# A change to a kernel

A Trainium2 kernel in Tile. Each change is traced through the code before it is run; then its result is given, and at the end why.

## The inputs

From the reference program:

~~~python
D_MODEL = 1024
BATCH = 1
SEQ = 512
DEPTH = 2
GLA_HEADS = 4
GLA_DK = 64
GLA_DV = 128
GLA_RANK = 16
GLA_TAU = 16.0
GLA_CHUNK = 64
DIFF_HEADS = 4
DIFF_DH = 64
DIFF_DV = 2 * DIFF_DH
Q_BLOCK = 128
REL_BUCKETS = 32
REL_MAX_DIST = 128
N_GROUPS = 4
EXPERTS_PER_GROUP = 8
N_EXPERTS = N_GROUPS * EXPERTS_PER_GROUP
TOP_K = 2
D_EXPERT = D_MODEL // 2
RMS_EPS = 1e-6
GLA_QK_W = GLA_HEADS * GLA_DK
GLA_V_W = GLA_HEADS * GLA_DV
DIFF_QK_W = DIFF_HEADS * 2 * DIFF_DH
DIFF_V_W = DIFF_HEADS * DIFF_DV
IN_SPLITS = (GLA_QK_W, GLA_QK_W, GLA_V_W, GLA_V_W, GLA_RANK, GLA_RANK,
             DIFF_QK_W, DIFF_QK_W, DIFF_V_W, D_MODEL, D_MODEL)
D_IN = GLA_QK_W * 2 + GLA_V_W * 2 + GLA_RANK * 2 + DIFF_QK_W * 2 + DIFF_V_W + D_MODEL * 2
HEAD_DIM = 64
D_MIX = D_MODEL
N_Q_HEADS = 8
N_KV_HEADS = 2
GQA_GROUP = N_Q_HEADS // N_KV_HEADS
ATTN_W = N_Q_HEADS * HEAD_DIM
KV_W = N_KV_HEADS * HEAD_DIM
N_SG_HEADS = 4
SG_W = N_SG_HEADS * HEAD_DIM
SG_CHUNK = 128
N_CONV_GROUPS = 4
def setup_inputs(seed=0):
    out = dict(first_inputs(seed))
    for name, value in second_inputs(seed + 1).items():
        if name != "x":
            out[name + "_2"] = value
    return out
def setup_inputs(seed=0):
    import zlib
    import numpy as np
    out = dict(_drawn_inputs(seed))
    spreads = {}
    factors = {'gla_b_up': 4.742,
     'gla_norm_g': 3.679,
     'diff_qnorm_g': 7.592,
     'diff_knorm_g': 8.0,
     'diff_lambda': 5.028,
     'diff_subnorm_g': 3.385,
     'b_router_group': 8.0,
     'b_router_expert': 5.876,
     'norm1_g_2': 3.873,
     'q_norm_g_2': 8.0,
     'k_norm_g_2': 8.0,
     'sg_norm_g_2': 8.0,
     'norm2_g_2': 5.01}
    for name, (base, spread) in spreads.items():
        noise = np.random.default_rng([zlib.crc32(name.encode()), seed]).standard_normal(out[name].shape)
        drawn = base * np.exp(spread * noise) if base else spread * noise
        out[name] = __import__('jax').numpy.asarray(drawn.astype(out[name].dtype))
    for name, factor in factors.items():
        out[name] = (out[name] * factor).astype(out[name].dtype)
    return out
~~~

## The kernel

This version passes the check below. Parts that the changes do not touch are left out, as marked.

~~~python
import math
from contextlib import ExitStack
import numpy as np
import concourse.bass as bass
import concourse.tile as tile
from concourse import mybir
from concourse.bass import ds
F32 = mybir.dt.float32
F32R = mybir.dt.float32r
BF = mybir.dt.bfloat16
I32 = mybir.dt.int32
U32 = mybir.dt.uint32
AF = mybir.ActivationFunctionType
OP = mybir.AluOpType
AX = mybir.AxisListType
PSUM = bass.MemoryType.PSUM
DRAM = bass.MemoryType.DRAM
S = 512
D = 1024
NT = 4
KD = 8
# ... lines 22 to 57 left out
    rows = np.arange(S) // 64
# ... lines 59 to 75 left out
class K:
    def __init__(s, nc, tc, a):
        s.nc, s.tc, s.a = nc, tc, a
        s.es = ExitStack()
        s.nload, s.rings, s.todo, s.bank = 0, [], [], s.mm
    def pool(s, name, bufs=1, es=None, **kw):
        return (es or s.es).enter_context(s.tc.tile_pool(name=name, bufs=bufs, reuse_waits=REUSE, **kw))
    def setup(s):
        nc, a = s.nc, s.a
        s.const = s.pool("const")
        s.small = s.pool("small", bufs=2)
        s.ring = s.pool("ring", bufs=RING)
        s.rings = [(s.ring, RING)]
        s.ps = s.pool("ps", space=PSUM)
        s.dram = s.pool("dram", space=DRAM)
        s.cols = s.const.tile([128, NCOLS], F32, name="cols")
        nc.gpsimd.dma_start(s.cols, a["cols"])
        s.xside = "left"
# ... lines 94 to 97 left out
        s.ident = s.const.tile([128, 128], F32, name="ident")
        s.nhalf = s.const.tile([128, 8], F32, name="nhalf")
        nc.vector.memset(s.nhalf, -0.5)
        s.smask = s.const.tile([128, 512], BF, name="smask")
        nc.vector.memset(s.smask, 1.0)
# ... lines 103 to 110 stand in the diff
        nc.scalar.activation(s.cact, s.col("c", 0, 8), AF.Silu)
        with ExitStack() as es:
            p0 = s.pool("setup", es=es, side="right")
            it = p0.tile([128, 128], I32, name="it")
# ... lines 115 to 119 left out
            for d in range(2):
# ... lines 121 to 123 left out
                nc.gpsimd.affine_select(f, f, pattern=[[1 if d == 0 else -1, 128]], base=0 if d == 0 else -1,
                                        channel_multiplier=-1 if d == 0 else 1, compare_op=OP.is_ge, fill=0.0)
# ... lines 126 to 130 left out
                s.mask.append(m)
        for j in range(4):
            s.todo.append((0, j))
        s.fill(4)
# ... lines 135 to 149 stand in the diff
    def new_x(s):
        s.x = s.pool("xp", es=s.xes, side=s.xside).tile([128, NT, D], F32, name="x")
    def load_x(s, src):
        for t in range(NT):
            s.nc.scalar.dma_start(s.x[:, t], src[t * 128:t * 128 + 128])
    def keep_x(s):
# ... lines 156 to 164 stand in the diff
        c = COLS[name] + i
        return s.cols[:, c:c + n]
    def acc(s, i):
        return s.ps.tile([128, 512], F32, name=f"acc{i}")
    def mm(s):
        return s.ps.tile([128, 512], F32, name="mm", bufs=2)
    def tr(s):
        return s.ps.tile([128, 512], F32, name="tr", bufs=2)
    def slot(s):
        pools = [p for p, n in s.rings for _ in range(n)]
        s.nload += 1
        return pools[s.nload % len(pools)].tile([128, 4096], F32, name="w")
    def load(s, *srcs):
        w = s.slot()
        o, v = 0, []
        for src in srcs:
            _, k, n = src.shape
            t = w[:, o:o + k * n].rearrange("p (k n) -> p k n", k=k)
            s.nc.sync.dma_start(t, src)
            v.append(t)
            o += k * n
        return v if len(v) > 1 else v[0]
    def split(s, w, new):
        _, k, n = w.shape
        t = new()
        hi = t[:, :k * n].rearrange("p (k n) -> p k n", k=k)
        lo = t[:, 1024:1024 + k * n].rearrange("p (k n) -> p k n", k=k)
# ... lines 192 to 195 left out
        mm = s.nc.tensor.matmul
        mm(out, lhsT=l[0], rhs=r[0], start=first, stop=False)
        mm(out, lhsT=l[0], rhs=r[1], start=False, stop=False)
        mm(out, lhsT=l[1], rhs=r[0], start=False, stop=last)
    def proj_tm(s, w, h, new, each=None, by_token=False):
        _, nk, n = w.shape
        u = min(nk, 1024 // n)
        units = [(k, min(k + u, nk)) for k in range(0, nk, u)]
        ps = {}
        def part(t, ku, ke, hi, lo):
            if t not in ps:
                ps[t] = s.acc(t)
            for k in range(ku, ke):
                tk = slice(t * 128, t * 128 + 128)
                s.mm3(ps[t][:, :n], (h[0](k)[:, tk], h[1](k)[:, tk]), (hi[:, k - ku], lo[:, k - ku]), k == 0, k == nk - 1)
            if ke == nk:
                each(t, ps[t])
        if by_token:
            ws = [s.split(w[:, ku:ke], new) for ku, ke in units]
            for t in range(NT):
                for (ku, ke), (hi, lo) in zip(units, ws):
                    part(t, ku, ke, hi, lo)
        else:
            for ku, ke in units:
                hi, lo = s.split(w[:, ku:ke], new)
                for t in range(NT):
                    part(t, ku, ke, hi, lo)
    def proj_fm(s, w, h, new, out):
        _, nk, m = w.shape
        hi, lo = s.split(w, new)
        for k in range(nk):
            s.mm3(out[:m], (hi[:, k], lo[:, k]), (h[0](k), h[1](k)), k == 0, k == nk - 1)
        return out
    def rstd(s, ss, n, width):
# ... lines 230 to 253 stand in the diff
            s.nc.scalar.copy(hT[0][o], p)
            s.nc.vector.tensor_sub(hT[1][o], p, hT[0][o].bitcast(F32))
        return f
    def put(s, dst, src):
        s.nc.scalar.copy(dst[0], src)
        s.nc.vector.tensor_sub(dst[1], src, dst[0].bitcast(F32))
# ... lines 260 to 262 left out
    def ks(s, hT, k0=0):
        return (lambda k: hT[0][:, k0 + k]), (lambda k: hT[1][:, k0 + k])
    def fill(s, n=1):
        for _ in range(min(n, len(s.todo))):
# ... lines 267 to 282 left out
    def row(s, pool, src, name, **kw):
        t = pool.tile([128, D], F32, name=name, **kw)
        s.nc.gpsimd.dma_start(t, src.to_broadcast([128, D]))
# ... lines 286 to 296 stand in the diff
        win = a["w_in"][l].rearrange("(k p) n -> p k n", p=128)
        lam_init = 0.8 - 0.6 * math.exp(-0.3 * l)
        esA, esH = ExitStack(), ExitStack()
# ... lines 300 to 318 stand in the diff
        nc.gpsimd.dma_start(rows, a["rows1"][l:l + 1].to_broadcast([128, 420]))
        r1 = lambda n: rows[:, ROWS1[n][0]:ROWS1[n][0] + ROWS1[n][1]]
        c["r1"] = r1
        c["wup"] = lp.tile([32, 4, 128], F32, name="wup")
# ... lines 323 to 332 left out
        qcol = lp.tile([128, 4], F32, name="qcol")
# ... lines 334 to 338 left out
        with ExitStack() as es:
            s.gla(c, s.pool("wk", bufs=2, es=es, side=B))
        with ExitStack() as es:
            s.diff(c, s.pool("dp", bufs=2, es=es, side=B))
        s.fill(20)
# ... lines 344 to 359 stand in the diff
        s.fill(2)
        w = s.load(win[:, :, 0:512])
        qs, ks = big4("qs"), big4("ks")
# ... lines 363 to 371 left out
        nc.scalar.activation(eb, eb, AF.Exp, scale=-1.0)
# ... lines 373 to 402 left out
        def gate(t, p):
# ... lines 404 to 406 left out
            nc.gpsimd.tensor_mul(g3, g3, gh[:, None, :].to_broadcast([128, 4, 128]))
        s.proj_tm(s.load(win[:, :, 1024:1536]), h, new, gate)
        AT = []
        for i in range(2):
# ... lines 411 to 417 stand in the diff
                p = s.mm()
                sl = slice(64 * d, 64 * d + 64)
# ... lines 420 to 424 left out
            pt = s.tr()
# ... lines 426 to 460 left out
            ss = s.small.tile([128, 4], F32, name="ss4", bufs=2)
# ... lines 462 to 464 left out
            nc.vector.tensor_mul(o, pv, ss[:, :, None].to_broadcast([128, 4, 128]))
            nc.vector.tensor_mul(o, o, gt[:, :, i * 128:i * 128 + 128])
            for t in range(NT):
                nc.tensor.transpose(po[:, t * 128:t * 128 + 128], o[:, t], s.ident)
# ... lines 469 to 475 stand in the diff
                nc.scalar.activation(sq, pt, AF.Square)
                s3 = sq.rearrange("p (h d) -> p h d", d=64)
                nc.vector.tensor_reduce(ss, s3, axis=AX.X, op=OP.add)
                s.rstd(ss, 8, 64)
# ... lines 480 to 482 left out
                nc.scalar.activation(dst[:, :, t * 128:t * 128 + 128], pt.rearrange("p (h n) -> p h n", h=4), AF.Copy,
                                     scale=col)
# ... lines 485 to 489 left out
        s.proj_tm(s.load(win[:, :, 2592:3104]), h, new, lambda t, p: nc.scalar.copy(dv[:, t], p))
        c["d"] = out + [dv]
    def diff(s, c, dp):
        nc, a, l, win, h = s.nc, s.a, c["l"], c["win"], s.ks(c["hT"])
# ... lines 494 to 500 stand in the diff
        def unit(i, t, po, TB):
            nonlocal n
            e, m = [], s.small.tile([128, 8], F32, name="dm", bufs=4)
            for j in range(2):
                sl = slice(64 * j, 64 * j + 64)
                lg = s.acc(n % 3)
# ... lines 507 to 527 left out
        def finish(i, po):
            o = dp.tile([128, 512], F32, name="wT")
            o3, p3 = o.rearrange("p (t d) -> p t d", t=4), po.rearrange("p (t d) -> p t d", t=4)
            ss = s.small.tile([128, 4], F32, name="ss4", bufs=2)
            nc.scalar.activation(o, po, AF.Square)
            nc.vector.tensor_reduce(ss, o3, axis=AX.X, op=OP.add)
            s.rstd(ss, 4, 128)
# ... lines 535 to 541 stand in the diff
            if m % 2 == 0:
                cm = slice(m * 128, m * 128 + 256)
                W["a"] = s.load(win[:, :, 3104 + m * 128:3360 + m * 128], wa[:, :, cm])
            cj = slice(m % 2 * 128, m % 2 * 128 + 128)
            o = ma[m // 4][:, m % 4]
            nc.scalar.activation(o, s.proj_fm(W["a"][0][:, :, cj], h, c["new"], s.mm()), AF.Tanh, scale=0.5)
            py = s.proj_fm(W["a"][1][:, :, cj], s.ks(c["oa"]), c["new"], s.mm())
# ... lines 549 to 554 left out
        for i in range(4):
# ... lines 556 to 558 left out
            po = s.acc(3)
            for t in range(NT):
# ... lines 561 to 564 left out
                else:
                    gate_b(g // 2)
# ... lines 567 to 583 stand in the diff
            hi, lo = mT[0][m // 4][:, m % 4], mT[1][m // 4][:, m % 4]
            nc.scalar.activation(hi, o, AF.Copy, scale=0.5)
# ... lines 586 to 695 stand in the diff
        nc.vector.tensor_copy(g8[:, :, :4], lg[:, :, :4])
        gm = rp.tile([128, NT, 8], F32, name="gm")
        gi = rp.tile([128, NT, 8], U32, name="gi")
        for t in range(NT):
            nc.vector.max(gm[:, t], g8[:, t])
# ... lines 701 to 712 stand in the diff
        em = rp.tile([128, NT, 8], F32, name="em")
        ei = rp.tile([128, NT, 8], U32, name="ei")
        for t in range(NT):
            nc.vector.max(em[:, t], me[:, t])
# ... lines 717 to 739 stand in the diff
            nc.tensor.matmul(rk[:, b], lhsT=s.tri, rhs=oh[:, b], start=True, stop=b == 0)
            for b2_ in range(b):
                nc.tensor.matmul(rk[:, b], lhsT=s.ones, rhs=oh[:, b2_], start=False, stop=b2_ == b - 1)
# ... lines 743 to 796 stand in the diff
            for j, p in enumerate((pg, pu)):
# ... lines 798 to 810 stand in the diff
            for j in range(2):
# ... lines 812 to 822 stand in the diff
        return G, hi, lo, n
    def combine(s, ys):
        nc = s.nc
        for t in range(NT):
            for j in range(2):
                c = slice(j * 512, j * 512 + 512)
                p = s.mm()
                for i, (G, hi, lo, n) in enumerate(ys):
                    for b, y in enumerate((hi, lo)):
                        nc.tensor.matmul(p, lhsT=G[:n, t * 128:t * 128 + 128], rhs=y[:n, c], start=i + b == 0,
                                         stop=i == len(ys) - 1 and b == 1)
                nc.vector.tensor_add(s.x[:, t, c], s.x[:, t, c], p)
# ... lines 835 to 838 left out
            new = lambda: wsp.tile([128, 2048], F32R, name="ws")
# ... lines 840 to 843 left out
    def second_mixer(s, l, hp, new, es):
        nc, a = s.nc, s.a
        win = a["w_in_2"][l].rearrange("(k p) n -> p k n", p=128)
        hT = s.pair(hp, KD, "hT")
        h = s.ks(hT)
# ... lines 849 to 855 stand in the diff
        tab = {}
        wsT = lp.tile([128, 4, 128], F32, name="wsT")
        with ExitStack() as e2:
            tp = s.pool("tp", es=e2, side="right")
# ... lines 860 to 877 left out
        wk = s.pool("wk", bufs=2, es=es, side="right")
        mT = s.pair(lp, KD, "mT")
# ... lines 880 to 916 left out
        s.proj_tm(w0, h, new, take_q, by_token=True)
        w1 = s.load(win[:, :, 512:768], win[:, :, 1024:1280])
# ... lines 919 to 922 left out
            ss = s.small.tile([128, 1], F32, name="ss", bufs=4)
# ... lines 924 to 927 left out
        w2 = s.load(win[:, :, 1536:2048])
# ... lines 929 to 992 left out
        wo = a["w_out_2"][l].rearrange("(k p) n -> p k n", p=128)
# ... lines 994 to 1000 left out
    def second_ffn(s, l, hp, new, es):
        nc, a = s.nc, s.a
        up = a["ffn_w_up_2"][l].rearrange("(k p) n -> p k n", p=128)
        dn = a["ffn_w_down_2"][l].rearrange("(k p) n -> p k n", p=128)
        hT = s.pair(hp, KD, "hT")
# ... lines 1006 to 1012 stand in the diff
            z = []
            for i, p in enumerate(ps):
# ... lines 1015 to 1024 left out
        for nj in (6, 6, 6, 4):
# ... lines 1026 to 1043 left out
            for c in range(2):
                s.proj_tm(s.load(dn[:, j0:j0 + nj, c * 512:c * 512 + 512]), s.ks(aT), new, s.add_x(c),
                          by_token=c == 1 and nj == 4)
            j0 += nj
    def store(s):
        o = s.a["out"].rearrange("b (t p) d -> p (b t) d", p=128)
        for t in range(NT):
            s.nc.sync.dma_start(o[:, t], s.x[:, t])
# ... lines 1052 to 1058 stand in the diff
    stages = stages or STAGES
    k = K(nc, tc, a)
    with k.es:
# ... lines 1062 to 1064 left out
        if stages[0] in ("M0", "M1"):
            k.todo += [(int(stages[0][1]), j) for j in range(4, 12)]
        k.fill(20)
        for st in stages:
            l = int(st[1])
# ... lines 1070 to 1077 stand in the diff
            if st[0] == "S":
                k.second(l)
        k.store()
        k.xes.close()
# ... lines 1082 to 1099 left out
~~~

## The check

Each version is built for the chip and then run in the instruction-level simulator with its race detector on. The run must end, and the outputs must be finite and agree with the reference within bounds. A version can fail by a data race, a semaphore race, a deadlock, NaN or inf, wrong values, a read of memory that it has not written, or a refusal by the build. The simulator fills memory that was never written with NaN and refuses most reads of bytes that still belong to an earlier tile. Tile gives a tile its slot at its first write; tiles of one tag take their slots in the order in which the code first writes them, while other ready work may be reordered; a deadlock over slots is found when the kernel is built. The race detector takes semaphore waits and drains, with what follows from them, as order. Queue order serves between TensorE's matmuls and transposes, except in the row-tile case below; on another engine it does not order a compute instruction's write after an earlier compute instruction's read, whatever the distance. It also counts as data races, when nothing orders them, two engines on one PSUM bank and 32-partition quadrant, reads included; two matmuls from different row tiles of one tiling mode into one bank and quadrant; and two Pool instructions in which different Q7 cores both read or both write the same 16 partitions, the cores being counted from each operand's start partition. A wait on an engine's compute instruction covers its earlier compute instructions. Most reads of SBUF or PSUM bytes last written under another tensor's name are refused, padding included.

## Change 1, to the kernel above

~~~diff
--- before.py
+++ after.py
@@ -103,8 +103,6 @@
         v = s.smask.rearrange("p (n c) -> p n c", c=64)
         nc.vector.memset(v[0:64, :, 0], 0.0)
         nc.vector.memset(v[64:128, :, 63], 0.0)
-        s.xs2d = s.dram.tile([S, D], F32, name="xs2d")
-        s.tab = s.dram.tile([3072, 2], F32, name="tab")
         s.xkeep = s.dram.tile([S, D], F32, name="xkeep")
         s.modd = s.dram.tile([DEPTH, 6144], F32, name="modd")
         s.cact = s.const.tile([128, KD], F32, name="cact")
@@ -135,15 +133,15 @@
     def bias_setup(s, wk):
         nc, a = s.nc, s.a
         rb = wk.tile([32, 4], F32, name="rb", bufs=1)
-        oh = wk.tile([32, 1024], F32, name="oh", tag="o")
         nc.gpsimd.dma_start(rb, a["rel_bias"])
-        nc.gpsimd.dma_start(oh, a["onehot"])
         s.bvec = s.dram.tile([4, 128, 1024], F32, name="bvec")
-        for h in range(4):
-            for c in range(2):
+        for c in range(2):
+            oh = wk.tile([32, 512], F32, name="oh", tag="o")
+            nc.gpsimd.dma_start(oh, a["onehot"][:, c * 512:c * 512 + 512])
+            for h in range(4):
                 bv = wk.tile([128, 512], F32, name="bv", tag="kend")
                 p = s.mm()
-                nc.tensor.matmul(p, lhsT=rb[:, h:h + 1].to_broadcast([32, 128]), rhs=oh[:, c * 512:c * 512 + 512],
+                nc.tensor.matmul(p, lhsT=rb[:, h:h + 1].to_broadcast([32, 128]), rhs=oh,
                                  start=True, stop=True)
                 nc.vector.tensor_copy(bv, p)
                 nc.gpsimd.dma_start(s.bvec[h, :, c * 512:c * 512 + 512], bv)
@@ -156,9 +154,6 @@
         for t in range(NT):
             s.nc.gpsimd.dma_start(s.xkeep[t * 128:t * 128 + 128], s.x[:, t])
         s.xd = s.xkeep
-    def open_ringb(s):
-        s.res = ExitStack()
-        s.rings.append((s.pool("ringb", bufs=RINGB, es=s.res, side=s.xside), RINGB))
     def other(s, side):
         return "right" if side == "left" else "left"
     def col(s, name, i=0, n=1):
@@ -230,24 +225,23 @@
         s.nc.vector.tensor_scalar(ss, ss, 1.0 / width, EPS, op0=OP.mult, op1=OP.add)
         s.nc.gpsimd.tensor_tensor(ss, ss, s.nhalf[:, :n], op=OP.pow)
         return ss
-    def norm(s, pool, gain, shift, put, rows=None, xbufs=2):
+    def norm(s, t, xs, gain, shift, put):
         nc = s.nc
+        ss = s.small.tile([128, 1], F32, name="ss", bufs=4)
+        nc.scalar.activation(xs, s.x[:, t], AF.Square, accum_out=ss)
+        s.rstd(ss, 1, D)
+        nc.vector.scalar_tensor_tensor(xs, s.x[:, t], ss, gain, op0=OP.mult, op1=OP.mult)
+        if shift is not None:
+            nc.vector.tensor_add(xs, xs, shift)
+        for h in range(2):
+            p = s.tr().rearrange("p (k n) -> p k n", k=4)
+            for k in range(4):
+                c = (4 * h + k) * 128
+                nc.tensor.transpose(p[:, k], xs[:, c:c + 128], s.ident)
+            put(t, h, p)
+    def norms(s, pool, gain, shift, put):
         for t in range(NT):
-            xs = pool.tile([128, D], F32, name="xs", bufs=xbufs)
-            ss = s.small.tile([128, 1], F32, name="ss", bufs=4)
-            nc.scalar.activation(xs, s.x[:, t], AF.Square, accum_out=ss)
-            s.rstd(ss, 1, D)
-            nc.vector.scalar_tensor_tensor(xs, s.x[:, t], ss, gain, op0=OP.mult, op1=OP.mult)
-            if shift is not None:
-                nc.vector.tensor_add(xs, xs, shift)
-            if rows is not None:
-                rows(t, xs)
-            for h in range(2):
-                p = s.tr().rearrange("p (k n) -> p k n", k=4)
-                for k in range(4):
-                    c = (4 * h + k) * 128
-                    nc.tensor.transpose(p[:, k], xs[:, c:c + 128], s.ident)
-                put(t, h, p)
+            s.norm(t, pool.tile([128, D], F32, name="xs", bufs=2), gain, shift, put)
     def put_split(s, hT):
         def f(t, h, p):
             o = (slice(None), slice(4 * h, 4 * h + 4), slice(t * 128, t * 128 + 128))
@@ -286,11 +280,13 @@
         return t
     def mod(s, l, i):
         return s.modd[l:l + 1, i * 1024:i * 1024 + 1024]
-    def mod_rows(s, l, which, g, pool):
-        gain = s.row(pool, s.mod(l, 3 * which + 1), "mgain")
-        base = s.row(pool, g[l:l + 1], "xs", bufs=2)
-        s.nc.vector.scalar_tensor_tensor(gain, gain, 1.0, base, op0=OP.add, op1=OP.mult)
-        return gain, s.row(pool, s.mod(l, 3 * which), "mshift")
+    def mod_rows(s, l, which, g, new):
+        nc = s.nc
+        gain, base, shift = new(), new(), new()
+        for r, src in ((gain, s.mod(l, 3 * which + 1)), (base, g[l:l + 1]), (shift, s.mod(l, 3 * which))):
+            nc.gpsimd.dma_start(r, src.to_broadcast([128, D]))
+        nc.vector.scalar_tensor_tensor(gain, gain, 1.0, base, op0=OP.add, op1=OP.mult)
+        return gain, shift
     def first_mixer(s, l):
         nc, a = s.nc, s.a
         A, B = s.xside, s.other(s.xside)
@@ -300,19 +296,22 @@
         with ExitStack() as es:
             np_ = s.pool("np", es=es, side=A)
             hT = s.pair(s.pool("hp", es=esH, side=B), KD, "hT")
-            gain, shift = s.mod_rows(l, 0, a["norm1_g"], np_)
-            s.norm(np_, gain, shift, s.put_split(hT))
+            gain, shift = s.mod_rows(l, 0, a["norm1_g"], lambda: np_.tile([128, D], F32, name="row", bufs=3))
+            s.norms(np_, gain, shift, s.put_split(hT))
         s.xes.close()
         s.xes = ExitStack()
         s.xside = B
         lp = s.pool("lp", es=esA, side=A)
         wsp = s.pool("wsp", bufs=3, es=esA, side=A)
-        bp = s.pool("bp", es=esA, side=A)
+        bq = s.pool("bq", es=esA, side=A)
+        esB = ExitStack()
+        bp = s.pool("bp", es=esB, side=A)
         v4 = lambda t: t.rearrange("p (a b) -> p a b", a=4)
         c = dict(l=l, win=win, hT=hT, lp=lp,
                  new=lambda: wsp.tile([128, 2048], F32R, name="ws"),
-                 big=lambda name, dt=F32: bp.tile([128, 2048], dt, name=name, tag="big", bufs=NBIG),
-                 big4=lambda name, dt=F32: v4(bp.tile([128, 2048], dt, name=name, tag="big", bufs=NBIG)))
+                 low=lambda name, dt=F32R: bq.tile([128, 2048], dt, name=name, tag="low", bufs=4),
+                 low4=lambda name, dt=F32R: v4(bq.tile([128, 2048], dt, name=name, tag="low", bufs=4)),
+                 big4=lambda name, dt=F32: v4(bp.tile([128, 2048], dt, name=name, tag="big", bufs=7)))
         c["wlr"] = lp.tile([128, KD, 32], F32, name="wlr")
         nc.gpsimd.dma_start(c["wlr"], win[:, :, 1536:1568])
         rows = lp.tile([128, 420], F32, name="rows1")
@@ -344,16 +343,20 @@
         esH.close()
         s.new_x()
         s.load_x(s.xd)
-        s.open_ringb()
-        with ExitStack() as es:
-            s.merge(c, s.row(s.pool("gp", es=es, side=B), s.mod(l, 2), "g1b"))
+        s.mes = ExitStack()
+        rows = s.pool("rows", es=s.mes, side=B)
+        s.mrow = lambda name="mrow": rows.tile([128, D], F32, name=name, tag="row", bufs=4)
+        gb = s.mrow()
+        nc.gpsimd.dma_start(gb, s.mod(l, 2).to_broadcast([128, D]))
+        s.gain, s.shift = s.mod_rows(l, 1, a["norm2_g"], s.mrow)
+        s.merge(c, gb, esB)
         esA.close()
     def gla(s, c, wk):
         nc, a, l, win, big4 = s.nc, s.a, c["l"], c["win"], c["big4"]
         new, h = c["new"], s.ks(c["hT"])
         s.bank = lambda: s.acc(0)
         v = c["v"] = big4("v")
-        s.proj_tm(s.load(win[:, :, 512:1024]), h, lambda: c["big"]("ws0", F32R), by_token=True,
+        s.proj_tm(s.load(win[:, :, 512:1024]), h, lambda: c["low"]("ws0"), by_token=True,
                   each=lambda t, p: nc.scalar.copy(v[:, t], p))
         if not hasattr(s, "bvec"):
             s.bias_setup(wk)
@@ -411,7 +414,7 @@
             t = wk.tile([128, 4, 128], F32, name=f"AT{i}", bufs=1)
             nc.gpsimd.memset(t, 0.0)
             AT.append(t)
-        oa = c["oa"] = big4("oah", F32R), big4("oal", F32R)
+        oa = c["oa"] = c["low4"]("oah"), c["low4"]("oal")
         for i in range(4):
             at = AT[i % 2]
             for d in range(2):
@@ -469,7 +472,7 @@
             s.put((oa[0][:, i], oa[1][:, i]), po)
         out = []
         for i, col in ((0, c["qcol"][:, 0:1]), (1, s.col("kn", l))):
-            dst = big4("dqk")
+            dst = c["low4"]("dqk", F32)
             def head_norm(t, pt, dst=dst, col=col):
                 sq = wk.tile([128, 512], F32, name="kend")
                 ss = s.small.tile([128, 8], F32, name="ssh", bufs=4)
@@ -494,7 +497,7 @@
         dq, dk, dv = c["d"]
         s.bank = s.mm
         qcol = c["qcol"]
-        ob = c["ob"] = c["big4"]("ob")
+        ob = c["ob"] = c["big4"]("obh", F32R), c["big4"]("obl", F32R)
         ma = c["ma"] = [c["big4"]("ma"), c["big4"]("ma")]
         sb = c["sb"] = [c["big4"]("sb"), c["big4"]("sb")]
         n = 0
@@ -535,7 +538,8 @@
             nc.vector.tensor_mul(o3, p3, ss[:, :, None].to_broadcast([128, 4, 128]))
             for t in range(NT):
                 nc.tensor.transpose(po[:, t * 128:t * 128 + 128], o[:, t * 128:t * 128 + 128], s.ident)
-            nc.scalar.activation(ob[:, i], po, AF.Copy, scale=qcol[:, 1:2])
+            nc.scalar.activation(ob[0][:, i], po, AF.Copy, scale=qcol[:, 1:2])
+            nc.vector.scalar_tensor_tensor(ob[1][:, i], po, qcol[:, 1:2], ob[0][:, i].bitcast(F32), op0=OP.mult, op1=OP.subtract)
         wa = a["w_branch_a"][l].rearrange("(k p) n -> p k n", p=128)
         W = {}
         def gate_a(m):
@@ -567,17 +571,13 @@
                 if g % 2:
                     s.fill(1)
             finish(i, po)
-    def merge(s, c, gb):
+    def merge(s, c, gb, esB):
         nc, a, l = s.nc, s.a, c["l"]
-        obh, obl = c["big4"]("obh", F32R), c["big4"]("obl", F32R)
-        for i in range(4):
-            s.put((obh[:, i], obl[:, i]), c["ob"][:, i])
-        mT = [[c["big4"]("mT", F32R) for _ in range(2)] for _ in range(2)]
+        mT = [[c["low4"]("mT") for _ in range(2)] for _ in range(2)]
         wb = a["w_branch_b"][l].rearrange("(k p) n -> p k n", p=128)
-        rings, s.rings = s.rings, s.rings[:1]
         W = s.load(wb)
         for m in range(8):
-            py = s.proj_fm(W[:, :, m * 128:m * 128 + 128], s.ks((obh, obl)), c["new"], s.mm())
+            py = s.proj_fm(W[:, :, m * 128:m * 128 + 128], s.ks(c["ob"]), c["new"], s.mm())
             o = c["sb"][m // 4][:, m % 4]
             nc.vector.scalar_tensor_tensor(o, o, 1.0, py, op0=OP.add, op1=OP.mult)
             nc.vector.tensor_add(o, o, c["ma"][m // 4][:, m % 4])
@@ -586,110 +586,135 @@
             nc.vector.scalar_tensor_tensor(lo, o, 0.5, hi.bitcast(F32), op0=OP.mult, op1=OP.subtract)
         h = tuple((lambda k, z=z: z[k // 4][:, k % 4]) for z in mT)
         wo = a["w_out"][l].rearrange("(k p) n -> p k n", p=128)
+        W = [s.load(wo[:, :, j * 512:j * 512 + 512]) for j in range(2)]
+        esB.close()
+        s.open_moe(l)
+        s.open_route(l)
         for j in range(2):
             cj = slice(j * 512, j * 512 + 512)
             def add(t, p):
                 nc.vector.tensor_mul(p, p, gb[:, cj])
                 nc.vector.tensor_add(s.x[:, t, cj], s.x[:, t, cj], p)
-            s.proj_tm(s.load(wo[:, :, cj]), h, c["new"] if j == 0 else lambda: c["big"]("ws1", F32R), add, by_token=j == 1)
-        s.rings = rings
-    def moe_consts(s, c):
+                if j:
+                    s.route_token(t)
+            extra = [lambda: s.rp.tile([128, 2048], F32R, name="ws1")] if j else []
+            s.proj_tm(W[j], h, lambda: (extra.pop() if extra else c["new"])(), add, by_token=j == 1)
+    def open_moe(s, l):
         nc = s.nc
+        mp = s.mp = s.pool("mp", es=s.mes, side=s.xside)
         big = dict(allow_small_or_imprecise_dtypes=True)
-        s.iota = c.tile([128, 512], F32, name="iota")
-        nc.gpsimd.iota(s.iota, pattern=[[1, 512]], base=0, channel_multiplier=0, **big)
-        s.ones = c.tile([128, 128], BF, name="ones")
+        s.iota = mp.tile([128, 512], F32, name="iota")
+        nc.gpsimd.iota(s.iota, pattern=[[1, 512]], base=-4096, channel_multiplier=0, **big)
+        s.xs = mp.tile([128, NT, D], F32, name="xsr")
+        s.oh = mp.tile([128, 8, 32], BF, name="oh")
+        s.slot_oh = mp.tile([128, 8, 64], BF, name="sloh")
+        s.over_oh = mp.tile([128, 8, 64], BF, name="ovoh")
+        s.over_e = mp.tile([128, 8, 16], BF, name="ove")
+        s.pt = mp.tile([128, 16, 2], F32, name="pt")
+        s.po = mp.tile([64, 16, 2], F32, name="po")
+        s.oe = mp.tile([128, 16], I32, name="oe")
+        s.nov = mp.tile([1, 1], I32, name="nov")
+        rb = s.pool("ringb", bufs=RINGB, es=s.mes, side=s.xside)
+        s.rings = [(rb, RINGB), (s.ring, RING)]
+        s.nload = -1
+    def open_route(s, l):
+        nc, a = s.nc, s.a
+        s.res = ExitStack()
+        rp = s.rp = s.pool("rp", es=s.res, side=s.xside)
+        big = dict(allow_small_or_imprecise_dtypes=True)
+        s.wr = rp.tile([128, KD, 36], F32, name="wr")
+        nc.gpsimd.dma_start(s.wr, a["wr"][l].rearrange("(k p) n -> p k n", p=128))
+        s.br = rp.tile([128, 36], F32, name="br")
+        nc.gpsimd.dma_start(s.br, a["rows1"][l:l + 1, 384:420].to_broadcast([128, 36]))
+        s.ones = rp.tile([128, 128], BF, name="ones")
         nc.vector.memset(s.ones, 1.0)
-        s.tok = c.tile([128, NT, 2], F32, name="tok")
-        nc.gpsimd.iota(s.tok, pattern=[[128, NT], [0, 2]], base=0, channel_multiplier=1, **big)
-        s.grp = c.tile([128, 32], F32, name="grp")
+        s.iota64 = rp.tile([128, 64], F32, name="iota64")
+        nc.gpsimd.iota(s.iota64, pattern=[[1, 64]], base=0, channel_multiplier=0, **big)
+        s.tok = rp.tile([128, NT, 2], F32, name="tok")
+        nc.gpsimd.iota(s.tok, pattern=[[128, NT], [0, 2]], base=-4096, channel_multiplier=1, **big)
+        s.grp = rp.tile([128, 32], F32, name="grp")
         nc.gpsimd.iota(s.grp, pattern=[[1, 4], [0, 8]], base=0, channel_multiplier=0, **big)
-        s.base = c.tile([128, 32], F32, name="base")
-        nc.gpsimd.iota(s.base, pattern=[[1, 16], [1024, 2]], base=0, channel_multiplier=0, **big)
-        s.thr = c.tile([128, 8], F32, name="thr")
+        s.thr = rp.tile([128, 8], F32, name="thr")
         nc.gpsimd.iota(s.thr, pattern=[[64, 8]], base=64, channel_multiplier=0, **big)
+        s.lg = rp.tile([128, NT, 36], F32, name="lg")
+    def route_token(s, t):
+        nc = s.nc
+        hT = s.rp.tile([128, KD, 128], F32, name="h2T", bufs=2)
+        def keep(t, h, p):
+            o = hT[:, 4 * h:4 * h + 4]
+            if h:
+                nc.scalar.copy(o, p)
+            else:
+                nc.vector.tensor_copy(o, p)
+        s.norm(t, s.xs[:, t], s.gain, s.shift, keep)
+        pl = s.mm()[:, :36]
+        for k in range(KD):
+            nc.tensor.matmul(pl, lhsT=hT[:, k], rhs=s.wr[:, k], start=k == 0, stop=k == KD - 1)
+        nc.vector.tensor_add(s.lg[:, t], pl, s.br)
     def moe(s, l):
         nc, a = s.nc, s.a
-        A = s.other(s.xside)
+        s.route(l)
+        s.res.close()
+        gb = s.mrow()
+        nc.gpsimd.dma_start(gb, s.mod(l, 5).to_broadcast([128, D]))
         with ExitStack() as es:
-            s.rings.append((s.pool("ringa", bufs=RINGA, es=es, side=A), RINGA))
-            lp = s.pool("lpm", es=es, side=A)
-            s.moe_consts(lp)
-            with ExitStack() as e2:
-                pt, oe, nov = s.route(l, lp, s.pool("rp", es=e2, side=A))
-            wk = s.pool("wkm", bufs=2, es=es, side=A)
-            gb = s.row(wk, s.mod(l, 5), "g2b", bufs=1)
-            xg = []
-            for i in range(2):
-                t = wk.tile([128, D], F32, name=f"xg{i}", bufs=1)
-                nc.gpsimd.memset(t, 0.0)
-                xg.append(t)
-            idx = lp.tile([128, 16], I32, name="idx")
-            nc.vector.tensor_copy(idx, pt[:, :, 0])
+            ra = s.pool("ringa", bufs=RINGA, es=es, side=s.other(s.xside))
+            s.rings.append((ra, RINGA))
+            wk = s.pool("wkm", bufs=2, es=s.mes, side=s.xside)
             w1 = a["w_expert_in"][l].rearrange("e (k p) n -> p e k n", p=128)
             w2 = a["w_expert_out"][l].rearrange("e (k p) n -> p e k n", p=128)
-            gather = lambda t, ix, n: nc.gpsimd.indirect_dma_start(
-                out=t[:n], out_offset=None, in_=s.xs2d, in_offset=bass.IndirectOffsetOnAxis(ap=ix, axis=0),
-                bounds_check=S - 1, oob_is_err=False)
-            todo = []
-            for i in range(16):
-                x = xg[i % 2]
-                gather(x, idx[:, i:i + 1], 128)
+            def weights(i):
                 W = {}
                 for h in range(2):
                     for e in range(2):
                         W[e, h] = s.load(w1[:, 2 * i + e, 4 * h:4 * h + 4])
                 for e in range(2):
                     W[e, 2] = s.load(w2[:, 2 * i + e])
-                todo.append(s.expert(x, W, 2, pt[:, i], gb, wk))
-                if i % 2:
-                    s.combine(todo)
-                    todo = []
-            n = nc.values_load(nov, min_val=0, max_val=15, skip_runtime_bounds_check_because="at most 15 by construction")
-            with s.tc.For_i(0, n, 1) as i:
-                e = nc.values_load(oe[0:1, ds(i, 1)], engines=[mybir.EngineType.SP], min_val=0, max_val=31,
-                                   skip_runtime_bounds_check_because="an expert of the table")
-                po = wk.tile([64, 2], F32, name="po", bufs=1)
-                nc.sync.dma_start(po, s.tab[ds(i * 64 + 2048, 64)])
-                io = wk.tile([64, 1], I32, name="io", bufs=1)
-                nc.vector.tensor_copy(io, po[:, 0:1])
-                gather(xg[0], io, 64)
-                W = {}
-                we1, we2 = w1[:, ds(e, 1)], w2[:, ds(e, 1)]
-                for h in range(2):
-                    W[0, h] = s.load(we1[:, 0, 4 * h:4 * h + 4])
-                W[0, 2] = s.load(we2[:, 0])
-                s.combine([s.expert(xg[0], W, 1, po, gb, wk)])
-        s.rings = s.rings[:1]
-        s.res.close()
-    def route(s, l, lp, rp):
-        nc, a = s.nc, s.a
-        pt = lp.tile([128, 16, 2], F32, name="pt")
-        oe = lp.tile([128, 16], I32, name="oe")
-        nov = lp.tile([1, 1], I32, name="nov")
-        wr = rp.tile([128, KD, 36], F32, name="wr")
-        nc.gpsimd.dma_start(wr, a["wr"][l].rearrange("(k p) n -> p k n", p=128))
-        br = rp.tile([128, 36], F32, name="br")
-        nc.gpsimd.dma_start(br, a["rows1"][l:l + 1, 384:420].to_broadcast([128, 36]))
-        fill = rp.tile([128, 24, 2], F32, name="fill")
-        nc.gpsimd.memset(fill[:, :, 0], 4096.0)
-        nc.gpsimd.memset(fill[:, :, 1], 0.0)
-        nc.gpsimd.dma_start(s.tab.rearrange("(p n) c -> p n c", p=128), fill)
-        hT = rp.tile([128, KD, 512], F32, name="h2T")
-        gain, shift = s.mod_rows(l, 1, a["norm2_g"], rp)
-        lg = rp.tile([128, NT, 36], F32, name="lg")
-        def keep(t, h, p):
-            o = hT[:, 4 * h:4 * h + 4, t * 128:t * 128 + 128]
-            if h:
-                nc.scalar.copy(o, p)
-            else:
-                nc.vector.tensor_copy(o, p)
-                return
-            pl = s.mm()[:, :36]
-            for k in range(KD):
-                nc.tensor.matmul(pl, lhsT=hT[:, k, t * 128:t * 128 + 128], rhs=wr[:, k], start=k == 0, stop=k == KD - 1)
-            nc.vector.tensor_add(lg[:, t], pl, br)
-        s.norm(rp, gain, shift, keep, rows=lambda t, xs: nc.gpsimd.dma_start(s.xs2d[t * 128:t * 128 + 128], xs))
+                return W
+            W = weights(0)
+            for i in range(16):
+                if i == OVER + 1:
+                    s.overflow(l, w1, w2, gb, wk)
+                P = wk.tile([128, NT, 128], F32, name="P")
+                for e in range(2):
+                    s.choose(wk, P[:, :, 64 * e:64 * e + 64], s.slot_oh, s.oh[:, :, 2 * i + e:2 * i + e + 1])
+                y = s.expert(P, W, 2, s.pt[:, i], gb, wk)
+                if i < 15:
+                    W = weights(i + 1)
+                s.combine([y])
+        s.rings = [(s.ring, RING)]
+        s.mes.close()
+    def choose(s, wk, P, slots, expert):
+        nc = s.nc
+        tmp = wk.tile([128, 8, 64], F32, name="ch", tag="h")
+        nc.vector.tensor_mul(tmp, slots, expert.to_broadcast([128, 8, 64]))
+        v = tmp.rearrange("p (t k) n -> p t k n", k=2)
+        nc.vector.tensor_add(P, v[:, :, 0], v[:, :, 1])
+    def overflow(s, l, w1, w2, gb, wk):
+        nc = s.nc
+        n = nc.values_load(s.nov, min_val=0, max_val=15, skip_runtime_bounds_check_because="at most 15 by construction")
+        pools = [p for p, n_ in s.rings for _ in range(n_)]
+        nload = s.nload
+        def load(j, src):
+            p = pools[(nload + 1 + j % 2) % len(pools)]
+            v = p.tile([128, 4096], F32, name="w").rearrange("p (k n) -> p k n", k=4)
+            nc.sync.dma_start(v, src)
+            return v
+        with s.tc.For_i(0, n, 1) as i:
+            e = nc.values_load(s.oe[0:1, ds(i, 1)], engines=[mybir.EngineType.SP], min_val=0, max_val=31,
+                               skip_runtime_bounds_check_because="an expert of the table")
+            po = wk.tile([64, 2], F32, name="poi", bufs=1)
+            nc.vector.tensor_copy(po, s.po[:, ds(i, 1)][:, 0])
+            P = wk.tile([128, NT, 128], F32, name="P")
+            s.choose(wk, P[:, :, :64], s.over_oh, s.over_e[:, :, ds(i, 1)])
+            we1, we2 = w1[:, ds(e, 1)], w2[:, ds(e, 1)]
+            W = {}
+            for h in range(2):
+                W[0, h] = load(h, we1[:, 0, 4 * h:4 * h + 4])
+            W[0, 2] = load(2, we2[:, 0])
+            s.combine([s.expert(P, W, 1, po, gb, wk)])
+    def route(s, l):
+        nc, a, rp, lg = s.nc, s.a, s.rp, s.lg
         bc = lambda v, *sh: v.to_broadcast(list(sh))
         g8 = rp.tile([128, NT, 8], F32, name="g8")
         nc.vector.memset(g8, -3.0e38)
@@ -701,12 +726,6 @@
             nc.vector.max_index(gi[:, t], gm[:, t], g8[:, t])
         grp = rp.tile([128, NT], F32, name="grpi")
         nc.vector.tensor_copy(grp, gi[:, :, 0])
-        ge = rp.tile([128, NT, 4], F32, name="ge")
-        nc.vector.tensor_sub(ge, lg[:, :, :4], bc(gm[:, :, 0:1], 128, NT, 4))
-        nc.scalar.activation(ge, ge, AF.Exp)
-        pg = rp.tile([128, NT], F32, name="pg")
-        nc.vector.tensor_reduce(pg, ge, axis=AX.X, op=OP.add)
-        nc.vector.reciprocal(pg, pg)
         me = rp.tile([128, NT, 32], F32, name="me")
         nc.vector.tensor_tensor(me, bc(s.grp[:, None, :], 128, NT, 32), bc(grp[:, :, None], 128, NT, 32), op=OP.not_equal)
         nc.vector.scalar_tensor_tensor(me, me, -1.0e30, lg[:, :, 4:], op0=OP.mult, op1=OP.add)
@@ -717,23 +736,9 @@
             nc.vector.max_index(ei[:, t], em[:, t], me[:, t])
         eid = rp.tile([128, NT, 2], F32, name="eid")
         nc.vector.tensor_copy(eid, ei[:, :, :2])
-        pe = rp.tile([128, NT, 8], F32, name="pe")
-        nc.vector.tensor_sub(pe, em, bc(em[:, :, 0:1], 128, NT, 8))
-        nc.scalar.activation(pe, pe, AF.Exp)
-        q = rp.tile([128, NT, 4], F32, name="q")
-        nc.vector.tensor_reduce(q[:, :, 0], pe, axis=AX.X, op=OP.add)
-        nc.vector.reciprocal(q[:, :, 0], q[:, :, 0])
-        nc.vector.tensor_mul(pe[:, :, :2], pe[:, :, :2], bc(q[:, :, 0:1], 128, NT, 2))
-        nc.vector.tensor_add(q[:, :, 1], pe[:, :, 0], pe[:, :, 1])
-        nc.vector.reciprocal(q[:, :, 1], q[:, :, 1])
-        nc.vector.tensor_mul(q[:, :, 2], q[:, :, 1], pg)
-        data = rp.tile([128, NT * 2, 2], F32, name="data")
-        d4 = data.rearrange("p (t k) c -> p t k c", t=4)
-        nc.vector.tensor_copy(d4[:, :, :, 0], s.tok)
-        nc.vector.tensor_mul(d4[:, :, :, 1], pe[:, :, :2], bc(q[:, :, 2:3], 128, NT, 2))
-        oh = rp.tile([128, 8, 32], BF, name="oh")
+        oh = s.oh
         ef = eid.rearrange("p t k -> p (t k)")
-        nc.vector.tensor_tensor(oh, bc(s.iota[:, None, :32], 128, 8, 32), bc(ef[:, :, None], 128, 8, 32), op=OP.is_equal)
+        nc.vector.tensor_tensor(oh, bc(s.iota64[:, None, :32], 128, 8, 32), bc(ef[:, :, None], 128, 8, 32), op=OP.is_equal)
         p = s.mm()
         rk = p[:, :256].rearrange("p (b e) -> p b e", b=8)
         for b in range(8):
@@ -743,54 +748,95 @@
         pc = s.mm()[:, :32]
         for b in range(8):
             nc.tensor.matmul(pc, lhsT=s.ones, rhs=oh[:, b], start=b == 0, stop=b == 7)
+        wide = rp.tile([128, 2048], F32, name="wide", tag="ws1")
+        cut = lambda o, n, b: wide[:, o:o + n].rearrange("p (a b) -> p a b", b=b)
+        tmp = cut(1792, 256, 32)
+        f = rp.tile([128, 4, 8], F32, name="f")
+        pos, q, ob, sel = (f[:, j] for j in range(4))
+        nc.vector.tensor_mul(tmp, rk, oh)
+        nc.vector.tensor_reduce(pos, tmp, axis=AX.X, op=OP.add)
+        nc.vector.tensor_tensor(s.slot_oh, bc(s.iota64[:, None, :], 128, 8, 64), bc(pos[:, :, None], 128, 8, 64), op=OP.is_equal)
+        ge = rp.tile([128, NT, 4], F32, name="ge")
+        nc.vector.tensor_sub(ge, lg[:, :, :4], bc(gm[:, :, 0:1], 128, NT, 4))
+        nc.scalar.activation(ge, ge, AF.Exp)
+        pg = rp.tile([128, NT], F32, name="pg")
+        nc.vector.tensor_reduce(pg, ge, axis=AX.X, op=OP.add)
+        nc.vector.reciprocal(pg, pg)
+        pe = rp.tile([128, NT, 8], F32, name="pe")
+        nc.vector.tensor_sub(pe, em, bc(em[:, :, 0:1], 128, NT, 8))
+        nc.scalar.activation(pe, pe, AF.Exp)
+        w = rp.tile([128, NT, 4], F32, name="q")
+        nc.vector.tensor_reduce(w[:, :, 0], pe, axis=AX.X, op=OP.add)
+        nc.vector.reciprocal(w[:, :, 0], w[:, :, 0])
+        nc.vector.tensor_mul(pe[:, :, :2], pe[:, :, :2], bc(w[:, :, 0:1], 128, NT, 2))
+        nc.vector.tensor_add(w[:, :, 1], pe[:, :, 0], pe[:, :, 1])
+        nc.vector.reciprocal(w[:, :, 1], w[:, :, 1])
+        nc.vector.tensor_mul(w[:, :, 2], w[:, :, 1], pg)
+        data = rp.tile([128, 2, NT, 2], F32, name="data")
+        nc.vector.tensor_copy(data[:, 0], s.tok)
+        nc.vector.tensor_mul(data[:, 1], pe[:, :, :2], bc(w[:, :, 2:3], 128, NT, 2))
+        data = data.rearrange("p c t k -> p c (t k)")
+        R = wide[:, 0:512].rearrange("p (c b e) -> p c b e", c=2, e=32)
+        for c in range(2):
+            nc.vector.tensor_mul(R[:, c], oh, bc(data[:, c, :, None], 128, 8, 32))
+        L = cut(512, 512, 64)
+        nc.scalar.copy(L, s.slot_oh)
+        Rv = R.rearrange("p c b (i h) -> p h b i c", h=2)
+        ps = s.mm()[:, :32].rearrange("p (i c) -> p i c", c=2)
+        for h in range(2):
+            for b in range(8):
+                nc.tensor.matmul(ps[64 * h:64 * h + 64], lhsT=L[:, b], rhs=Rv[:, h, b], start=b == 0, stop=b == 7)
+        nc.vector.tensor_copy(s.pt, ps)
         cnt = rp.tile([128, 3, 32], F32, name="cnt")
         nc.vector.tensor_copy(cnt[:, 0], pc)
-        big = rp.tile([128, 32, 8], F32, name="cmp")
+        big = cut(1536, 256, 8)
         nc.vector.tensor_tensor(big, bc(cnt[:, 0, :, None], 128, 32, 8), bc(s.thr[:, None, :], 128, 32, 8), op=OP.is_gt)
         nc.vector.tensor_reduce(cnt[:, 1], big, axis=AX.X, op=OP.add)
         nc.vector.tensor_tensor_scan(cnt[:, 2], s.smask[:, 1:33], cnt[:, 1], 0.0, op0=OP.mult, op1=OP.add)
-        big2 = rp.tile([128, 16, 32], F32, name="cmp2")
-        nc.vector.tensor_tensor(big2, bc(cnt[:, 2][:, None, :], 128, 16, 32), bc(s.iota[:, :16, None], 128, 16, 32), op=OP.is_le)
+        big2 = cut(1024, 512, 32)
+        nc.vector.tensor_tensor(big2, bc(cnt[:, 2][:, None, :], 128, 16, 32), bc(s.iota64[:, :16, None], 128, 16, 32), op=OP.is_le)
         eo = rp.tile([128, 16], F32, name="eo")
         nc.vector.tensor_reduce(eo, big2, axis=AX.X, op=OP.add)
-        nc.vector.tensor_scalar(oe, eo, 31.0, None, op0=OP.min)
-        nc.vector.tensor_copy(nov, cnt[0:1, 2, 31:32])
+        nc.vector.tensor_scalar(s.oe, eo, 31.0, None, op0=OP.min)
+        nc.vector.tensor_copy(s.nov, cnt[0:1, 2, 31:32])
         nc.vector.tensor_sub(cnt[:, 2], cnt[:, 2], cnt[:, 1])
-        f = rp.tile([128, 4, 8], F32, name="f")
-        tmp = rp.tile([128, 8, 32], F32, name="tmp")
-        for j, src in ((0, rk), (1, bc(s.base[:, None, :], 128, 8, 32)), (2, bc(cnt[:, 2][:, None, :], 128, 8, 32))):
-            nc.vector.tensor_mul(tmp, src, oh)
-            nc.vector.tensor_reduce(f[:, j], tmp, axis=AX.X, op=OP.add)
-        pos, ba, ob, sel = (f[:, j] for j in range(4))
-        nc.vector.tensor_scalar(sel, pos, 64.0, None, op0=OP.is_lt)
-        nc.vector.scalar_tensor_tensor(ba, pos, 16.0, ba, op0=OP.mult, op1=OP.add)
-        nc.vector.scalar_tensor_tensor(ob, ob, 64.0, pos, op0=OP.mult, op1=OP.add)
-        nc.vector.tensor_scalar(ob, ob, 1984.0, None, op0=OP.add)
-        nc.vector.tensor_sub(ba, ba, ob)
-        nc.vector.tensor_mul(ba, ba, sel)
-        ad = rp.tile([128, 8], I32, name="ad")
-        nc.vector.tensor_add(ad, ba, ob)
+        nc.vector.tensor_mul(tmp, bc(cnt[:, 2][:, None, :], 128, 8, 32), oh)
+        nc.vector.tensor_reduce(ob, tmp, axis=AX.X, op=OP.add)
+        over = rp.tile([128, 8, 8], F32, name="over")
+        nc.vector.tensor_tensor(over, bc(pos[:, :, None], 128, 8, 8), bc(s.thr[:, None, :], 128, 8, 8), op=OP.is_ge)
+        nc.vector.tensor_reduce(q, over, axis=AX.X, op=OP.add)
+        nc.vector.scalar_tensor_tensor(pos, q, -64.0, pos, op0=OP.mult, op1=OP.add)
+        nc.vector.tensor_add(ob, ob, q)
+        nc.vector.tensor_scalar(sel, q, 0.0, None, op0=OP.is_gt)
+        nc.vector.tensor_mul(ob, ob, sel)
+        nc.vector.tensor_scalar(ob, ob, -1.0, None, op0=OP.add)
+        nc.vector.tensor_tensor(s.over_oh, bc(s.iota64[:, None, :], 128, 8, 64), bc(pos[:, :, None], 128, 8, 64), op=OP.is_equal)
+        nc.vector.tensor_tensor(s.over_e, bc(s.iota64[:, None, :16], 128, 8, 16), bc(ob[:, :, None], 128, 8, 16), op=OP.is_equal)
+        for c in range(2):
+            nc.vector.tensor_mul(R[:, c, :, :16], s.over_e, bc(data[:, c, :, None], 128, 8, 16))
+        nc.scalar.copy(L, s.over_oh)
+        Rv = R.rearrange("p c b i -> p b i c")
+        ps = s.mm()[:64, :32].rearrange("p (i c) -> p i c", c=2)
         for b in range(8):
-            nc.gpsimd.indirect_dma_start(out=s.tab, out_offset=bass.IndirectOffsetOnAxis(ap=ad[:, b:b + 1], axis=0),
-                                         in_=data[:, b], in_offset=None)
-        nc.gpsimd.dma_start(pt, s.tab[:2048].rearrange("(p i) c -> p i c", i=16))
-        return pt, oe, nov
-    def expert(s, x, W, ne, tg, gb, wk):
+            nc.tensor.matmul(ps, lhsT=L[:, b], rhs=Rv[:, b, :16], start=b == 0, stop=b == 7)
+        nc.vector.tensor_copy(s.po, ps)
+    def expert(s, P, W, ne, tg, gb, wk):
         nc = s.nc
         n = 64 * ne
         mm = nc.tensor.matmul
-        xT = wk.tile([128, KD, 128], F32, name="xT")
+        xT = s.mrow("xT").rearrange("p (k n) -> p k n", k=KD)
         for h in range(2):
             p = s.tr()
             for k in range(4):
-                kk = 4 * h + k
-                nc.tensor.transpose(p[:, k * 128:k * 128 + n], x[:n, kk * 128:kk * 128 + 128], s.ident[:n, :n])
+                c = (4 * h + k) * 128
+                for t in range(NT):
+                    mm(p[:, k * 128:k * 128 + n], lhsT=s.xs[:, t, c:c + 128], rhs=P[:, t, :n], start=t == 0, stop=t == NT - 1)
             o, i = xT[:, 4 * h:4 * h + 4, :n], p.rearrange("p (k n) -> p k n", k=4)[:, :, :n]
             if h:
                 nc.scalar.copy(o, i)
             else:
                 nc.vector.tensor_copy(o, i)
-        G = wk.tile([128, 512], F32R, name="G", bufs=2)
+        G = wk.tile([128, 512], F32R, name="G", bufs=1)
         nc.vector.tensor_scalar(G[:n], s.iota[:n], tg[:n, 0:1], None, op0=OP.is_equal)
         pg, pu = s.acc(0), s.acc(1)
         for k in range(KD):
@@ -798,13 +844,13 @@
                 for e in range(ne):
                     mm(p[64 * e:64 * e + 64], lhsT=xT[:, k, 64 * e:64 * e + 64],
                        rhs=W[e, k // 4][:, k % 4, j * 512:j * 512 + 512], start=k == 0, stop=k == KD - 1)
-        h = wk.tile([128, 512], F32, name="h", bufs=1)
+        h = wk.tile([128, 512], F32, name="h")
         nc.scalar.activation(h[:n], pg[:n], AF.Silu)
         nc.vector.tensor_mul(h[:n], h[:n], pu[:n])
         p = s.tr()
         for k in range(4):
             nc.tensor.transpose(p[:, k * 128:k * 128 + n], h[:n, k * 128:k * 128 + 128], s.ident[:n, :n])
-        hT = wk.tile([128, 4, 128], F32, name="hT")
+        hT = wk.tile([128, 4, 128], F32, name="hT", bufs=1)
         nc.scalar.copy(hT[:, :, :n], p.rearrange("p (k n) -> p k n", k=4)[:, :, :n])
         py = [s.acc(2), s.acc(3)]
         for k in range(4):
@@ -812,11 +858,11 @@
                 for e in range(ne):
                     mm(py[j][64 * e:64 * e + 64], lhsT=hT[:, k, 64 * e:64 * e + 64],
                        rhs=W[e, 2][:, k, j * 512:j * 512 + 512], start=k == 0, stop=k == 3)
-        hi = wk.tile([128, D], F32R, name="yh")
-        lo = wk.tile([128, D], F32R, name="yl")
+        hi = wk.tile([128, D], F32R, name="yh", bufs=1)
+        lo = wk.tile([128, D], F32R, name="yl", bufs=1)
         for j in range(2):
             c = slice(j * 512, j * 512 + 512)
-            y = wk.tile([128, 512], F32, name="y")
+            y = wk.tile([128, 512], F32, name="y", tag="h")
             nc.vector.scalar_tensor_tensor(y[:n], py[j][:n], tg[:n, 1:2], gb[:n, c], op0=OP.mult, op1=OP.mult)
             nc.scalar.copy(hi[:n, c], y[:n])
             nc.vector.tensor_sub(lo[:n, c], y[:n], hi[:n, c].bitcast(F32))
@@ -849,7 +895,7 @@
         lp = s.pool("lp", es=es)
         with ExitStack() as e2:
             np_ = s.pool("np", es=e2, side="right")
-            s.norm(np_, s.row(np_, a["norm1_g_2"][l:l + 1], "gain"), None, s.put_split(hT))
+            s.norms(np_, s.row(np_, a["norm1_g_2"][l:l + 1], "gain"), None, s.put_split(hT))
         rows = lp.tile([128, 896], F32, name="rows2")
         nc.gpsimd.dma_start(rows, a["rows2"][l:l + 1].to_broadcast([128, 896]))
         r2 = lambda n: rows[:, ROWS2[n][0]:ROWS2[n][0] + ROWS2[n][1]]
@@ -1006,7 +1052,7 @@
         lp = s.pool("lp2", es=es)
         with ExitStack() as e2:
             np_ = s.pool("np", es=e2, side="right")
-            s.norm(np_, s.row(np_, a["norm2_g_2"][l:l + 1], "gain"), None, s.put_split(hT))
+            s.norms(np_, s.row(np_, a["norm2_g_2"][l:l + 1], "gain"), None, s.put_split(hT))
         wk = s.pool("wk", bufs=2, es=es, side="right")
         h = s.ks(hT)
         def act(j, ps, dst):
@@ -1052,7 +1098,7 @@
 RING = 2
 RINGA = 4
 RINGB = 2
-NBIG = 10
+OVER = 7
 REUSE = "tile"
 STAGES = ["D0", "M0", "D1", "M1", "S0", "S1"]
 def body(nc, tc, stages=None, **a):
@@ -1070,8 +1116,6 @@
             if st[0] == "D":
                 k.first_mixer(l)
             if st[0] == "M":
-                if len(k.rings) == 1:
-                    k.open_ringb()
                 k.moe(l)
                 if l == 0:
                     k.keep_x()
~~~

### Trace

1. Hunks, roughly in diff order.
- Setup: DRAM tiles `xs2d` and `tab` go.
- `bias_setup`: loop order swapped, `oh` becomes [32,512] per half, tag "o".
- `open_ringb` goes. `norm` works on one token block; `norms` wraps it.
- `mod_rows` takes an allocator.
- `first_mixer`: tag "big" falls from 10 to 7 in `bp` (`esB`); new tag "low" has 4 in `bq`; `rows` pool has 4 rows.
- gla and diff: ws0, oah, oal, dqk move to "low"; `ob` is split at once into hi and lo.
- `merge`: closes `bp` early, opens MoE pools, routes per token block.
- `route`: tables come from one-hot matmuls, not DRAM scatter.
- `moe`/`expert`: gather by matmul with `P`; the overflow loop moves to i == 8.
- Callers and constants: `norms`, OVER = 7.

2. `bias_setup`: does each half of `bvec` get the right one-hot? For c=0 `oh` holds columns 0:512 and feeds four heads; c=1 takes 512:1024. The matmul rhs is the whole [32,512] tile, and the destination is still `s.bvec[h, :, c*512...]`. Same values.

3. "low" has four slots. The V projection is by_token with nk=8, n=512, u=2, so four splits are live together: ws0 fills exactly 4. They end with the projection. Then oah, oal and two dqk make 4. `mT` needs 4 in `merge`: oa's last reader is `gate_a` and dqk's last reader is in `diff`, both emitted earlier. No wait runs backwards.

4. "big" has seven. At the end of `diff`: dv (if it is in "big"; its allocation is left out), obh, obl, ma×2, sb×2 = 7, exactly fitting. The peak inside `gla` depends on left-out allocations (lines 363-402). The previous ten also held oah, oal and, at times, four ws0 or two dqk, so the reduction has matching departures. The printed lines show no excess.

5. `ob` split: ACT writes `ob[0]` from `po` with `scale=qcol[:,1:2]`; DVE computes `po*qcol - ob[0]`. One tensor input is PSUM, the other SBUF, the scalar SBUF: legal, as the Trainium skill's PSUM page allows one PSUM tensor input. Two engines read one bank, but the DVE instruction needs `ob[0]`, so the data dependency orders it after ACT.

6. Pool order. Side A: lp, wsp, bq, bp; `esB.close()` removes the top. Side B: xp, rows, mp, ringb, rp; `s.res.close()` removes rp, then wkm takes its place. ringa goes on A after `esA.close()`. `s.mes.close()` unwinds wkm, ringb, mp, rows. Each side is last in, first out. Every `bp` reader (sb, ma, ob) is emitted before the close.

7. `merge`: both wo halves are loaded before use. With only `ring` (2 slots), the second waits for wb's readers, all emitted earlier. For j=1 four splits are live: one "ws1" in rp plus three in wsp (bufs=3). `extra.pop()` supplies the first only. It fits.

8. rows has four slots: merge's gb, gain, base, shift. base ends after `mod_rows`, gb after the projection, gain and shift after token block 3. MoE's gb then keeps one slot and xT cycles through the other three. `modd` entries 3 and 4 are written by the `s.fill` calls, emitted before `merge`.

9. Space in bytes. Merge: B is 16384+16384+about 21600+32768+about 21350 = 108486; A is 24576+32768+about 4800 of printed lp; ring 32768. That is about 203400. MoE: xp, rows, mp, ringb about 87140; wkm P 4096, h 4096, G 2048, hT 2048, yh and yl 8192, poi 32, so 20512; ringa 65536; ring 32768: about 205950. The Trainium skill's SBUF page gives about 208 KiB, 212992. About 7000 remains for const and small. Printed const and small entries are near 2 KiB; NCOLS and some tiles are left out, so the sum cannot be completed. This stays a residual risk.

10. `route` banks: mm has two. rk takes one, pc the other. The third, `ps`, needs rk's release, given by `tensor_mul(tmp, rk, oh)` before it. pc is read after `s.pt` is copied; the fourth mm follows. No cycle. rk's groups open and close in turn, so a later start clears bits only of finished columns.

11. `wide` cuts: R 0:512, L 512:1024, big2 1024:1536, big 1536:1792, tmp 1792:2048. They are disjoint, and each is written before its read. The second L and R writes follow the first matmuls through tracked dependencies; `Rv[:, b, :16]` reads only the 16 columns rewritten.

12. Table values. Expert 2i+h lands at `ps[64*h:...]` column i, matching `P[:, :, 64*e:...]` with expert 2i+e. The two h groups occupy different quadrants of the bank, so one start does not clear the other. Do empty slots matter? They give token 0 and weight 0; `iota` starts at -4096 and ends at -3585, so G is zero there. Real tokens are -4096+128t+p, all matched.

13. Overflow arithmetic: pos=0 gives q=0, sel=0, ob=-1, no match in 0..15. pos=64 gives q=1, pos 0, ob = base+1-1 = base. pos=130 gives q=2, pos 2, ob = base+1. Counts use cnt > 64, 128, ..., so cnt=65 gives one chunk. These agree. `slot_oh` is computed before pos is reduced.

14. Gather: out[feature, slot] sums `xs[token, feature]*P[token, slot]` over four t, start at t=0. Four k groups follow one another in one bank, each finished before the next start. For n=64 only the written columns are copied. `s.xs` sits in mp, which outlives rp.

15. Weight slots: list rb,rb,ring,ring,ra×4, nload -1. weights(0) takes 0..5; weights(1) takes 6,7,0,1,2,3, waiting on expert 0's reads already emitted. At i=8 nload=53; W(8) holds 0..5, with two ra. The loop uses indexes 6,7,6, all ra: two free slots, three loads. The third waits for `W[0,0]`, read at k=0..3, which needs only the first load. No cycle; the back edge is a barrier.

16. Loop operands: `s.po[:, ds(i,1)][:,0]` is [64,2]; `over_e` at ds(i,1) is [128,8,1], bf16 and element aligned. P, xT, G and hT are read only where n=64 wrote. Tag "h" serves choose's tmp, h and y, 2048 bytes each, never more than two needed at once. G, yh and yl with one buffer wait for the previous `combine`.

17. Weighing: no certain fault appears in printed lines. The main doubts are unseen space and the seven "big" slots. The riskiest new access is the loop's third ring load, closed by `p = pools[(nload + 1 + j % 2) % len(pools)]` landing in ra, whose other two slots hold W(8). The forecast is a pass, with a build refusal the next likeliest outcome.

Verdict before the run: it passes the check (chance of passing: 77 in 100).

### Result

The version deadlocked.

~~~text
DeadlockException: Deadlock detected!
Tile w_5963 (needed by I-5964, InstDMACopy from kernel.py::178) is waiting for a slot of tag 'w' (without tag= or offset=, a tile's tag is its name) of pool 'ringb' (bufs=2); all of that tag's slots are held by w_5644, w_5646.
Tile w_5967 (needed by I-5968, InstDMACopy from kernel.py::178) is waiting for a slot of tag 'w' (without tag= or offset=, a tile's tag is its name) of pool 'ring' (bufs=2); all of that tag's slots are held by w_5648, w_5650.
Tile w_5716 (needed by I-5695, BassTileLoopBlock from kernel.py::703) is waiting for a slot of tag 'w' (without tag= or offset=, a tile's tag is its name) of pool 'ringa' (bufs=4); only 2 of that tag's slots are held (by w_5652, w_5654), but this control-flow block can't start until as many are free as its body uses.
If the tiles on a line above must be live at the same time, raise bufs= for their tag or give some of them another tag.
  line 1140, in kernel: with tile.TileContext(nc, schedule_with_timeline_sim=True) as tc:
~~~

## Trying a fix

The first two lines name later loads: ringb is held by w_5644 and w_5646, ring by w_5648 and w_5650. The third names the loop block: w_5716 needs ringa, where w_5652 and w_5654 hold two of four slots. With `OVER = 7`, `overflow` runs at i == 8 after `weights(8)`, whose loads 48 to 53 take entries 0 to 5 and are read only after the loop. Since `nload` is 53, the body loads use entries 6, 7, 6, all ringa. `j % 2` repeats an entry, not a slot: three tiles in a pool of four likely ask for three slots, and two are free. Step 15's wait inside the body cannot help. The free pair must be a whole two-slot pool. `OVER = 6` gives that and keeps the prefetch.

~~~diff
--- before.py
+++ after.py
@@ -1099,5 +1099,5 @@
 RINGA = 4
 RINGB = 2
-OVER = 7
+OVER = 6
 REUSE = "tile"
 STAGES = ["D0", "M0", "D1", "M1", "S0", "S1"]
~~~

At i == 7, W(7) took loads 42 to 47, entries 2 to 7: ring and all of ringa. The loop then uses entries 0, 1, 0, both slots of ringb, free once expert 6 has read its weights. Its third load waits inside the body for `W[0, 0]`, read by the gate and up matmuls, so no cycle remains. The total space is unchanged. A hidden fault in the new routing or a race is the main risk; a pass is likelier. Chance of passing: 80 in 100.

The patched version passed the check.

The run confirms that a two-slot pool admits the loop with its three tiles; no chip run was made. The patch cures the fault and gives up only the place of the loop, one expert earlier. "The free pair must be a whole two-slot pool" is too strong: reading W(8) before the loop would also free the slots. The cure rests on the rotation: a new `RINGA`, `RINGB`, `RING` or `OVER` needs a recount.

## Why change 1 failed

The rule comes from the message itself: a control-flow block cannot start until as many slots are free as its body uses. The runs bear out that three tiles are charged as more than two slots in a pool of four, and fit in two where the pool has two. In the earlier kernel the loop followed all sixteen experts, so no prefetched weights were waiting for a later reader.

On a chip. The build stops while the instructions are being ordered, so no program exists and nothing reaches a chip.

The trace in hindsight. Step 15 reached the place and counted it rightly: "two free slots, three loads". It then closed with "The third waits for `W[0,0]`... No cycle", assuming that reuse inside the loop body lowers to two what the loop needs at entry. Such reuse does exist where a tag has fewer slots than tiles: in the patched version three tiles of tag "w" share ringb's two slots, and four of tag "h" (`tmp`, `h` and two `y`) share two. In ringa, with four slots, it could not be counted on. Demanding three free slots at entry against two would have given the deadlock.

Step 17 repeats the error by naming `p = pools[(nload + 1 + j % 2) % len(pools)]` as the line that closes the risk. The "back edge is a barrier" remark in step 15 concerns successive trips and says nothing about entry to the block. The residual space doubt of step 9 was not what failed, and the patched version, with the same pools, built.

To carry over. When a Tile loop or another control-flow block stands between a load and its reader, count the tiles that the body uses per pool and tag, up to that tag's `bufs`, and compare the count with the slots free at loop entry or already held by those tiles; do not lower it for reuse inside the body while the tag has slots for all of them.
